# A change to a kernel

A Trainium2 kernel in Tile for eight cores. Each change is traced through the code before it is run; then its result is given, and at the end why.

## The inputs

From the reference program:

~~~python
D_MODEL = 1024
BATCH = 1
SEQ = 1024
DEPTH = 1
GRID_W = 64
CTX_LEN = 256
HEAD_DIM = 64
A_HEADS = 8
A_KV_HEADS = 2
A_GROUPS = A_HEADS // A_KV_HEADS
B_HEADS = 8
B_KV_HEADS = 2
B_GROUPS = B_HEADS // B_KV_HEADS
WINDOW = 128
BLOCK = 128
ROPE_THETA = 10000.0
D_FF = 2816
CONV_WIDTH = 3
LN_EPS = 1e-5
QK_EPS = 1e-6
N_MOD = 6
DEEPNORM_ALPHA = (2.0 * DEPTH) ** 0.25
DEEPNORM_BETA = (8.0 * DEPTH) ** -0.25
OFF_QA = 0
OFF_KA = OFF_QA + A_HEADS * HEAD_DIM
OFF_VA = OFF_KA + A_KV_HEADS * HEAD_DIM
OFF_QB = OFF_VA + A_KV_HEADS * HEAD_DIM
OFF_KB = OFF_QB + B_HEADS * HEAD_DIM
OFF_VB = OFF_KB + B_KV_HEADS * HEAD_DIM
OFF_GA = OFF_VB + B_KV_HEADS * HEAD_DIM
OFF_GB = OFF_GA + D_MODEL
IN_COLS = OFF_GB + D_MODEL
kernel_name = "hybrid_window_axial_gqa_convffn_dit_layer"
_drawn_inputs = setup_float32
def setup_float32(seed: int = 0) -> dict:
    key = jax.random.key(0)
    ks = jax.random.split(key, 24)
    f32 = jnp.float32
    def normal(k, shape, scale):
        return jax.random.normal(k, shape, f32) * scale
    L = DEPTH
    return {
        "x": normal(ks[0], (BATCH, SEQ, D_MODEL), 1.0),
        "c": normal(ks[1], (BATCH, D_MODEL), 1.0),
        "ctx": normal(ks[2], (BATCH, CTX_LEN, D_MODEL), 1.0),
        "c_ctx": normal(ks[3], (D_MODEL,), 1.0),
        "w_mod": normal(ks[4], (L, D_MODEL, N_MOD * D_MODEL), 0.5 * D_MODEL ** -0.5),
        "b_mod": normal(ks[5], (L, N_MOD * D_MODEL), 0.02),
        "w_in": normal(ks[6], (L, D_MODEL, IN_COLS), D_MODEL ** -0.5),
        "b_in": normal(ks[7], (L, IN_COLS), 0.02),
        "attn_sink": normal(ks[8], (L, A_HEADS), 0.5),
        "q_norm_g": 1.0 + normal(ks[9], (L, HEAD_DIM), 0.05),
        "k_norm_g": 1.0 + normal(ks[10], (L, HEAD_DIM), 0.05),
        "w_branch_a": normal(ks[11], (L, A_HEADS * HEAD_DIM, D_MODEL), (A_HEADS * HEAD_DIM) ** -0.5),
        "w_branch_b": normal(ks[12], (L, B_HEADS * HEAD_DIM, D_MODEL), (B_HEADS * HEAD_DIM) ** -0.5),
        "w_out": normal(ks[13], (L, D_MODEL, D_MODEL), DEEPNORM_BETA * D_MODEL ** -0.5),
        "ln1_g": 1.0 + normal(ks[14], (L, D_MODEL), 0.05),
        "ln1_b": normal(ks[15], (L, D_MODEL), 0.02),
        "w_up": normal(ks[16], (L, D_MODEL, 2 * D_FF), D_MODEL ** -0.5),
        "conv_w": normal(ks[17], (L, CONV_WIDTH, 2 * D_FF), CONV_WIDTH ** -0.5),
        "conv_b": normal(ks[18], (L, 2 * D_FF), 0.02),
        "w_down": normal(ks[19], (L, D_FF, D_MODEL), DEEPNORM_BETA * D_FF ** -0.5),
        "ln2_g": 1.0 + normal(ks[20], (L, D_MODEL), 0.05),
        "ln2_b": normal(ks[21], (L, D_MODEL), 0.02),
    }
def setup_float32(seed=0):
    import zlib
    import numpy as np
    out = dict(_drawn_inputs(seed))
    spreads = {}
    factors = {'ctx': 8.0,
     'c_ctx': 4.175,
     'b_mod': 6.204,
     'b_in': 8.0,
     'attn_sink': 8.0,
     'q_norm_g': 8.0,
     'k_norm_g': 8.0,
     'w_branch_a': 3.036,
     'ln1_b': 2.857,
     'conv_b': 8.0,
     'ln2_b': 2.756}
    for name, (base, spread) in spreads.items():
        noise = np.random.default_rng([zlib.crc32(name.encode()), seed]).standard_normal(out[name].shape)
        drawn = base * np.exp(spread * noise) if base else spread * noise
        out[name] = jnp.asarray(drawn.astype(out[name].dtype))
    for name, factor in factors.items():
        out[name] = (out[name] * factor).astype(out[name].dtype)
    return out
def setup_inputs():
    return {k: jnp.asarray(v).astype(jnp.bfloat16) for k, v in setup_float32(0).items()}
~~~

## The kernel

This version passes the check below.

~~~python
from contextlib import ExitStack
import ml_dtypes
import numpy as np
import concourse.bass as bass
import concourse.tile as tile
from concourse import mybir
F32 = mybir.dt.float32
F16 = mybir.dt.float16
BF16 = mybir.dt.bfloat16
ACT = mybir.ActivationFunctionType
ALU = mybir.AluOpType
AX = mybir.AxisListType
NC = 8
P = 128
D = 1024
KT = 8
FF = 2816
NFF = FF // P
CX = 32
NT = P + CX
ALPHA = 2.0 ** 0.25
LN_EPS = 1e-5
QK_EPS = 1e-6
NEG = -1.0e30
VO, CK, CV, SLOT = 256, 386, 450, 482
WIN = 386
DEPTH = 4
ALLCORES = ("core_a", "core_b", "hbm")
def input_shard_spec():
    return {
        "x": (None, ALLCORES, None),
        "ctx": (None, ALLCORES, None),
        "c": (None, ALLCORES),
        "c_ctx": (ALLCORES,),
        "w_mod": (None, ALLCORES, None),
    }
def _tables():
    pos = np.arange(1024)
    inv = 10000.0 ** (-np.arange(16, dtype=np.float64) / 16)
    d = np.arange(P) % 64
    ang = np.where(d[:, None] < 32, (pos // 64)[None, :], (pos % 64)[None, :]) * inv[d % 16][:, None]
    cos = np.cos(ang).astype(np.float16).reshape(P, NC, P).transpose(1, 0, 2)
    sin = np.sin(ang).astype(np.float16).reshape(P, NC, P).transpose(1, 0, 2)
    sel = np.zeros((NC, P, 2, NC), np.float16)
    for c in range(NC):
        if c > 0:
            sel[c, :, 1, c - 1] = 1
        if c < NC - 1:
            sel[c, :, 0, c + 1] = 1
    rope = np.concatenate([cos, sin, sel.reshape(NC, P, 2 * NC)], axis=2)
    i = np.arange(P)
    prev = np.where(i[None, :] >= i[:, None], 0.0, NEG)
    nxt = np.where(i[None, :] <= i[:, None], 0.0, NEG)
    full = np.full((P, P), NEG)
    masks = np.zeros((NC, P, 4, P), ml_dtypes.bfloat16)
    for c in range(NC):
        pm = prev if c > 0 else full
        nm = nxt if c < NC - 1 else full
        masks[c, :, 0], masks[c, :, 1], masks[c, :, 2], masks[c, :, 3] = pm, nm, pm.T, nm.T
    eye = np.eye(P)
    rot = np.zeros((P, P))
    for m in range(P):
        if m % 32 < 16:
            rot[m + 16, m] = -1.0
        else:
            rot[m - 16, m] = 1.0
    blk = (i[:, None] // 64 == i[None, :] // 64) / 64.0
    cst = np.concatenate([eye, -eye, rot, blk], axis=1).astype(np.float16)
    return rope.reshape(NC * P, -1), masks.reshape(NC * P, 4 * P), cst
def kernel(tc, ins, outs):
    nc = tc.nc
    pid = nc.partition_id()
    with tc.manual_schedule():
        _layer(tc, ins, outs[0], pid)
def _layer(tc, ins, out, pid):
    nc = tc.nc
    groups = [list(range(NC))]
    rope_np, mask_np, cst_np = _tables()
    rope_d = nc.inline_tensor(rope_np, name="rope_tab")
    mask_d = nc.inline_tensor(mask_np, name="mask_tab")
    cst_d = nc.inline_tensor(cst_np, name="cst_tab")
    x, ctx = ins["x"][0], ins["ctx"][0]
    w_mod, w_in = ins["w_mod"][0], ins["w_in"][0]
    w_up, w_down = ins["w_up"][0], ins["w_down"][0]
    def kp(ap):
        return ap.rearrange("(k p) c -> p k c", p=P)
    with ExitStack() as es:
        cp = es.enter_context(tc.sbuf_pool(name="cp", bufs=1))
        wp = es.enter_context(tc.sbuf_pool(name="wp", bufs=1))
        up = es.enter_context(tc.sbuf_pool(name="up", bufs=4))
        ap_ = es.enter_context(tc.sbuf_pool(name="ap", bufs=1))
        tp = es.enter_context(tc.sbuf_pool(name="tp", bufs=2))
        ps = es.enter_context(tc.psum_pool(name="ps", bufs=3))
        def st(shape=(P, 512), dt=F32):
            return ps.tile(list(shape), dt, name="st")
        def ob(shape=(P, 512), dt=F32):
            return ps.tile(list(shape), dt, name="ob", bufs=2)
        def mb_(shape=(P, 512), dt=F32):
            return ps.tile(list(shape), dt, name="mb")
        def order(inst, earlier, sync=False):
            for e_ in earlier:
                cls = mybir.DependencyClass.Sync if sync else mybir.DependencyClass.NoSync
                tc.add_manual_dep(inst.ins, e_.ins.name,
                                  mybir.DependencyInfo(cls, mybir.DependencyReason.DATA), reason="issue order")
            return inst
        SP, AQ = nc.sync, nc.scalar
        bulk = []
        def load(dst, src):
            i_ = SP.dma_start(out=dst, in_=src)
            if len(bulk) >= DEPTH:
                order(i_, [bulk[-DEPTH]], sync=True)
            bulk.append(i_)
            return i_
        class Gather:
            def __init__(self, *dsts):
                self.dsts, self.n = dsts, 0
                self.cm = tc.collective(replica_groups=groups, shared_outs=list(dsts), sems=len(dsts))
                self.cc = self.cm.__enter__()
            def send(self, dst, src):
                sem = self.cc.sems[self.n]
                inc = self.cc.remote_dma_broadcast_einops(dst, src, remote_sem=sem, repeat="R p f -> S p R f")
                self.cc.wait_inc(sem, inc, acquire=[self.dsts[self.n]])
                self.n += 1
                if self.n == len(self.dsts):
                    self.cm.__exit__(None, None, None)
        mall = cp.tile([P, NC, 32], F32, name="mall")
        ga = Gather(mall[:])
        cc2 = cp.tile([P, 2], BF16, name="cc2")
        AQ.dma_start(out=cc2[:, 0:1], in_=ins["c"].rearrange("o p -> p o"))
        AQ.dma_start(out=cc2[:, 1:2], in_=ins["c_ctx"].rearrange("(p o) -> p o", o=1))
        wm1 = up.tile([P, 2048], BF16, name="wup")
        for h in range(2):
            load(wm1[:, h * 1024:(h + 1) * 1024], w_mod[:, h * 1024:(h + 1) * 1024])
        cst = cp.tile([P, 4 * P], F16, name="cst")
        AQ.dma_start(out=cst[:], in_=cst_d[:, :])
        i16, ni16, rotm = cst[:, 0:P], cst[:, P:2 * P], cst[:, 2 * P:3 * P]
        rowsb = cp.tile([48, P], BF16, name="rowsb")
        AQ.dma_start(out=rowsb[:], in_=ins["b_mod"][0].rearrange("(k p) -> k p", p=P))
        xn = ap_.tile([P, D], BF16, name="xn")
        load(xn[:], x[:, :])
        cn = ap_.tile([CX, D], BF16, name="cn")
        load(cn[:], ctx[:, :])
        rows2 = cp.tile([54, P], BF16, name="rows2")
        b_in = ins["b_in"]
        SP.dma_start(out=rows2[0:28, :], in_=b_in[0].rearrange("(k p) -> k p", p=P))
        for r0, n_ in ((44, "q_norm_g"), (45, "k_norm_g")):
            SP.dma_start(out=rows2[r0:r0 + 1, :].rearrange("o (j d) -> o j d", j=2),
                         in_=ins[n_][:, :].unsqueeze(1).broadcast_to([1, 2, 64]))
        wkv = up.tile([P, KT, 2, 256], BF16, name="wup")
        wa = wp.tile([P, KT, 2, 512], BF16, name="wA")
        load(wkv[:, :, 1, :], kp(w_in)[:, :, 1280:1536])
        load(wkv[:, :, 0, :], kp(w_in)[:, :, 512:768])
        rope = cp.tile([P, 2 * P + 16], F16, name="rope")
        SP.dma_start(out=rope[:], in_=rope_d[bass.ds(pid * P, P), :])
        vb = cp.tile([P, 2, P], BF16, name="vb")
        SP.dma_start(out=vb[:, 0, :], in_=b_in[:, 640:768].broadcast_to([P, P]))
        SP.dma_start(out=vb[:, 1, :], in_=b_in[:, 1408:1536].broadcast_to([P, P]))
        for br, c0 in ((0, 768), (1, 0)):
            for h in range(2):
                load(wa[:, h * 4:(h + 1) * 4, br, :], kp(w_in)[:, h * 4:(h + 1) * 4, c0:c0 + 512])
        wg = wp.tile([P, KT, 2048], BF16, name="wB")
        def load_gate(h):
            return load(wg[:, :, h * 256:(h + 1) * 256], kp(w_in)[:, :, 1536 + h * 256:1792 + h * 256])
        ksrc = [ap_.tile([P, SLOT], F16, name="ksrc%d" % br) for br in range(2)]
        kall2 = ap_.tile([P, 2, NC, SLOT], F16, name="kall")
        kall = [kall2[:, br] for br in range(2)]
        vctx = ap_.tile([P, 2, 4, 65], F16, name="vctx")
        qall = ap_.tile([P, 2, 2, 4, P], F16, name="qall")
        mz = ap_.tile([P, 16, 65], F16, name="mz")
        vs = []
        for br in range(2):
            nc.vector.memset(ksrc[br][:], 0.0)
            for b_, n_ in ((0, P), (CK, CX)):
                nc.vector.memset(ksrc[br][64:65, b_:b_ + n_], 1.0)
                nc.vector.memset(ksrc[br][0:1, b_ + n_:b_ + 2 * n_], 1.0)
            vs.append(ksrc[br][:, VO:CK].rearrange("p (h c) -> p h c", c=65))
            nc.vector.memset(vs[br][:, :, 64:65], 1.0)
        nc.vector.memset(qall[:], 0.0)
        nc.vector.memset(mz[:], 0.0)
        epsq = cp.tile([P, 1], F32, name="epsq")
        nc.vector.memset(epsq[:], QK_EPS)
        epsz = cp.tile([P, 1], F32, name="epsz")
        nc.vector.memset(epsz[:], LN_EPS / ALPHA ** 2)
        epsl = cp.tile([P, 1], F32, name="epsl")
        nc.vector.memset(epsl[:], LN_EPS)
        onD = cp.tile([P, P], BF16, name="onD")
        nc.vector.memset(onD[:], 1.0 / D)
        nc.vector.memset(vctx[:, :, :, 64:65], 1.0)
        qa = [[qall[:, br, g] for g in range(2)] for br in range(2)]
        ib = cp.tile([P, P], BF16, name="ib")
        nc.gpsimd.tensor_copy(ib[:], i16)
        def warm(n, tile_, rhs):
            for _ in range(n):
                nc.tensor.matmul(tile_, onD[:], rhs, start=True, stop=True)
        nc.scalar.preload_act_table_set("natural_log_exp_and_others")
        th = cp.tile([P, 2], F32, name="th")
        nc.scalar.activation(th[:], cc2[:], ACT.Exp, scale=-1.0)
        AQ.dma_start(out=rows2[28:36, :], in_=ins["ln1_g"][0].rearrange("(k p) -> k p", p=P))
        AQ.dma_start(out=rows2[36:44, :], in_=ins["ln1_b"][0].rearrange("(k p) -> k p", p=P))
        for r0, c0 in ((46, 768), (50, 0)):
            AQ.dma_start(out=rows2[r0:r0 + 4, :].rearrange("j (g d) -> j g d", g=2),
                         in_=b_in[0, c0:c0 + 512].rearrange("(g j d) -> j g d", g=2, j=4))
        nc.vector.tensor_scalar(th[:], th[:], 1.0, None, ALU.add)
        nc.vector.reciprocal(th[:], th[:])
        sc = cp.tile([P, 2], F16, name="sc")
        nc.vector.tensor_tensor(sc[:], th[:], cc2[:], ALU.mult)
        pm = ob((P, 16, 2))
        for t in range(16):
            nc.tensor.matmul(pm[:, t, :], wm1[:, t * P:(t + 1) * P], sc[:], start=True, stop=True)
        msend = cp.tile([P, 32], F32, name="msend")
        nc.vector.tensor_copy(msend[:], pm[:].rearrange("p t c -> p (t c)"))
        ga.send(mall[:], msend[:])
        ga = Gather(kall[0], kall[1])
        xT = ap_.tile([P, KT, NT], F16, name="xT")
        tx = mb_((P, KT * P), BF16)
        for k in range(KT):
            nc.tensor.transpose(tx[:, k * P:(k + 1) * P], xn[:, k * P:(k + 1) * P], ib[:])
        nc.scalar.copy(xT[:, :, 0:P], tx[:].rearrange("p (k t) -> p k t", k=KT))
        tcx = mb_((P, KT * CX), BF16)
        for k in range(KT):
            nc.tensor.transpose(tcx[:, k * CX:(k + 1) * CX], cn[:, k * P:(k + 1) * P], ib[0:CX, 0:CX])
        nc.vector.tensor_copy(xT[:, :, P:NT], tcx[:].rearrange("p (k t) -> p k t", k=KT))
        tb = st((P, 48), BF16)
        nc.tensor.transpose(tb[:], rowsb[:], ib[0:48, 0:48])
        bmod = cp.tile([P, 48], F32, name="bmod")
        nc.vector.tensor_copy(bmod[:], tb[:])
        for b0 in (8, 32):
            nc.vector.tensor_scalar(bmod[:, b0:b0 + 8], bmod[:, b0:b0 + 8], 1.0, None, ALU.add)
        warm(5, st()[:], mz[:].rearrange("p a b -> p (a b)")[:, 0:512])
        t5 = st((P, 54), BF16)
        nc.tensor.transpose(t5[:], rows2[:], ib[0:54, 0:54])
        mod1 = cp.tile([P, 16, 2], F32, name="mod1")
        nc.vector.tensor_reduce(mod1[:].rearrange("p t c -> p (t c)"), mall[:].rearrange("p r f -> p f r"), AX.X, ALU.add)
        nc.vector.tensor_tensor(mod1[:], mod1[:], bmod[:, 0:16].unsqueeze(2).broadcast_to([P, 16, 2]), ALU.add)
        hT = ap_.tile([P, KT, NT], F16, name="hT")
        hct = tp.tile([P, KT, CX], F32, name="varp", bufs=1)
        nc.gpsimd.tensor_tensor(hct[:], xT[:, :, P:NT], mod1[:, 8:16, 1:2].broadcast_to([P, KT, CX]), ALU.mult)
        nc.gpsimd.tensor_tensor(hT[:, :, P:NT], hct[:], mod1[:, 0:8, 1:2].broadcast_to([P, KT, CX]), ALU.add)
        for k in range(KT):
            if k % 3 == 2:
                nc.scalar.activation(hT[:, k, 0:P], xT[:, k, 0:P], ACT.Identity,
                                     scale=mod1[:, 8 + k, 0:1], bias=mod1[:, k, 0:1])
            else:
                nc.vector.tensor_scalar(hT[:, k, 0:P], xT[:, k, 0:P], mod1[:, 8 + k, 0:1], mod1[:, k, 0:1],
                                        ALU.mult, ALU.add)
        hx = hT[:, :, 0:P]
        hc = hT[:, :, P:NT]
        vec = cp.tile([P, 54], F32, name="vec")
        nc.vector.tensor_copy(vec[:], t5[:])
        bin_, l1g, l1b = vec[:, 0:28], vec[:, 28:36], vec[:, 36:44]
        bq = vec[:, 46:54].rearrange("p (b j) -> p b j", b=2)
        cos, sin = rope[:, 0:P], rope[:, P:2 * P]
        cosg = cp.tile([P, 2, P], F16, name="cosg")
        rotg = cp.tile([P, 2, P], F16, name="rotg")
        def gains(j):
            nc.vector.tensor_scalar(rotg[:, j, :], rotm, vec[:, 44 + j:45 + j], None, ALU.mult)
            nc.vector.tensor_scalar(cosg[:, j, :], cos, vec[:, 44 + j:45 + j], None, ALU.mult)
        gains(1)
        pk = [ob((P, NT)), ob((P, NT))]
        pv, pvc = st((P, 256)), st((P, 2, CX))
        kt = tp.tile([P, 2, NT], F16, name="kt", bufs=1)
        sqk = tp.tile([P, NT], BF16, name="sqq", bufs=1)
        vk = tp.tile([P, NT], F32, name="varp", bufs=1)
        rk = tp.tile([P, NT], F16, name="rstd", bufs=1)
        ka, kb = tp.tile([P, 2, P], F16, name="ra"), tp.tile([P, 2, P], F16, name="rb")
        halves = ((0, slice(0, 64)), (1, slice(64, P)))
        def k_mm(br):
            for k in range(KT):
                nc.tensor.matmul(pk[br][:, 0:P], wkv[:, k, 1 - br, 0:P], hx[:, k, :], start=(k == 0), stop=(k == KT - 1))
            for k in range(KT):
                nc.tensor.matmul(pk[br][:, P:NT], wkv[:, k, 1 - br, 0:P], hc[:, k, :], start=(k == 0), stop=(k == KT - 1))
        def vc_mm(br):
            for k in range(KT):
                nc.tensor.matmul(pvc[:, br, :], wkv[:, k, 1 - br, P:256], hc[:, k, :], start=(k == 0), stop=(k == KT - 1))
        def v_out(br):
            nc.vector.tensor_tensor(vs[br][:, :, 0:64], pv[:, (1 - br) * P:(2 - br) * P].rearrange("p (h c) -> p h c", c=64),
                                    vb[:, 1 - br, :].rearrange("p (h c) -> p h c", c=64), ALU.add)
            b_ = 11 if br == 0 else 5
            nc.scalar.activation(ksrc[br][:, CV:CV + CX], pvc[:, br, :], ACT.Identity, bias=bin_[:, b_:b_ + 1])
        k_mm(0)
        for k in range(KT):
            nc.tensor.matmul(pv[:], hx[:, k, :], wkv[:, k, :, P:256], start=(k == 0), stop=(k == KT - 1))
        nc.vector.tensor_scalar(kt[:, 0, :], pk[0][:], bin_[:, 10:11], None, ALU.add)
        nc.scalar.activation(sqk[:], pk[0][:], ACT.Square, bias=bin_[:, 10:11])
        rpb, ssb, rpa = mb_((P, P)), mb_((P, NT)), mb_((P, P))
        nc.tensor.matmul(rpb[:], rotg[:, 1, :], kt[:, 0, 0:P], start=True, stop=True)
        nc.tensor.matmul(ssb[:], cst[:, 3 * P:4 * P], sqk[:], start=True, stop=True)
        nc.scalar.activation(vk[:], ssb[:], ACT.Ln, bias=epsq[:])
        nc.scalar.activation(rk[:], vk[:], ACT.Exp, scale=-0.5)
        for br in range(2):
            vc_mm(br)
        k_mm(1)
        nc.vector.tensor_tensor(ka[:, 0, :], kt[:, 0, 0:P], cosg[:, 1, :], ALU.mult)
        nc.vector.tensor_tensor(kb[:, 0, :], rpb[:], sin, ALU.mult)
        nc.vector.tensor_tensor(ka[:, 0, :], ka[:, 0, :], kb[:, 0, :], ALU.add)
        v_out(0)
        for g, s in halves:
            nc.vector.tensor_tensor(ksrc[0][s, g * P:(g + 1) * P], ka[s, 0, :], rk[s, 0:P], ALU.mult)
            klast = nc.vector.scalar_tensor_tensor(ksrc[0][s, CK + g * CX:CK + (g + 1) * CX], kt[s, 0, P:NT],
                                                   vec[s, 45:46], rk[s, P:NT], ALU.mult, ALU.mult)
        ga.send(kall[0], ksrc[0][:])
        nc.vector.tensor_scalar(kt[:, 1, :], pk[1][:], bin_[:, 4:5], None, ALU.add)
        nc.tensor.matmul(rpa[:], rotm, kt[:, 1, 0:P], start=True, stop=True)
        nc.vector.tensor_tensor(ka[:, 1, :], kt[:, 1, 0:P], cos, ALU.mult)
        for g, s in halves:
            nc.scalar.copy(ksrc[1][s, CK + g * CX:CK + (g + 1) * CX], kt[s, 1, P:NT])
        v_out(1)
        nc.vector.tensor_tensor(kb[:, 1, :], rpa[:], sin, ALU.mult)
        for g, s in halves:
            nc.vector.tensor_tensor(ksrc[1][s, g * P:(g + 1) * P], ka[s, 1, :], kb[s, 1, :], ALU.add)
        ga.send(kall[1], ksrc[1][:])
        order(load_gate(4), [klast], sync=True)
        for h in (5, 6, 7, 0, 1, 2, 3):
            load_gate(h)
        wm2 = up.tile([P, 4096], BF16, name="wup")
        for h in range(2):
            load(wm2[:, h * 2048:(h + 1) * 2048], w_mod[:, 2048 + h * 2048:4096 + h * 2048])
        mask = cp.tile([P, 4, P], BF16, name="mask")
        SP.dma_start(out=mask[:], in_=mask_d[bass.ds(pid * P, P), :])
        sinkb = cp.tile([P, 8], BF16, name="sinkb")
        SP.dma_start(out=sinkb[:], in_=ins["attn_sink"][:, :].broadcast_to([P, 8]))
        rows3 = cp.tile([P, 2, P], BF16, name="rows3")
        cwr = ins["conv_w"][0].rearrange("t (k p) -> (t k) p", p=P)
        SP.dma_start(out=rows3[0:88, 0, :], in_=cwr[0:88, :])
        SP.dma_start(out=rows3[0:44, 1, :], in_=cwr[88:132, :])
        SP.dma_start(out=rows3[44:88, 1, :], in_=ins["conv_b"][0].rearrange("(k p) -> k p", p=P))
        wba = wp.tile([P, 4, D], BF16, name="wba")
        wbb = wp.tile([P, 4, D], BF16, name="wbb")
        wo = wp.tile([P, KT, D], BF16, name="wo")
        for w_, n_ in ((wbb, "w_branch_b"), (wba, "w_branch_a")):
            for h in range(2):
                load(w_[:, h * 2:h * 2 + 2], kp(ins[n_][0])[:, h * 2:h * 2 + 2])
        for h in range(4):
            load(wo[:, h * 2:h * 2 + 2], kp(ins["w_out"][0])[:, h * 2:h * 2 + 2])
        gains(0)
        hbg = cp.tile([P, 16], F32, name="hbg")
        nc.vector.tensor_scalar(hbg[:], vec[:, 12:28], 0.5, None, ALU.mult)
        f2 = lambda z: z.rearrange("p j t -> p (j t)")
        tg = ap_.tile([P, 16, P], F16, name="tg")
        def gate_mm(dst, m):
            for k in range(KT):
                nc.tensor.matmul(dst, wg[:, k, m * P:(m + 1) * P], hx[:, k, :], start=(k == 0), stop=(k == KT - 1))
        def gate_act(src, m):
            nc.scalar.activation(tg[:, m, :], src, ACT.Tanh, scale=0.5, bias=hbg[:, m:m + 1])
        qts = []
        for br in range(2):
            pq = ob()
            wv = wa[:, :, br, :].rearrange("p k (g j d) -> p k j g d", g=2, j=4)
            for j in range(4):
                for k in range(KT):
                    for g in range(2):
                        nc.tensor.matmul(pq[g * 64:(g + 1) * 64, j * P:(j + 1) * P], wv[:, k, j, g, :], hx[:, k, :],
                                         start=(k == 0), stop=(k == KT - 1))
            qt = tp.tile([P, 512], F16, name="qt")
            for j in range(4):
                nc.scalar.activation(qt[:, j * P:(j + 1) * P], pq[:, j * P:(j + 1) * P], ACT.Identity,
                                     bias=bq[:, br, j:j + 1])
            if br == 0:
                sqq = tp.tile([P, 512], BF16, name="sqq", bufs=1)
                nc.scalar.activation(sqq[:], qt[:], ACT.Square)
            qts.append(qt)
        v3 = lambda z: z.rearrange("p (j t) -> p j t", j=4)
        ssq, rpq = st(), st()
        nc.tensor.matmul(ssq[:], cst[:, 3 * P:4 * P], sqq[:], start=True, stop=True)
        vq = tp.tile([P, 512], F32, name="varp", bufs=1)
        rq = tp.tile([P, 512], F16, name="rstd", bufs=1)
        nc.scalar.activation(vq[:], ssq[:], ACT.Ln, bias=epsq[:])
        rqi = nc.scalar.activation(rq[:], vq[:], ACT.Exp, scale=-0.5)
        nc.scalar.preload_act_table_set("exp_and_others")
        for br in range(2):
            ct, rt = ((cosg[:, 0, :], rotg[:, 0, :]), (cos, rotm))[br]
            if br == 1:
                rpq = st()
            nc.tensor.matmul(rpq[:], rt, qts[br][:], start=True, stop=True)
            a = tp.tile([P, 512], F16, name="ra")
            b = tp.tile([P, 512], F16, name="rb")
            nc.vector.tensor_tensor(v3(a[:]), v3(qts[br][:]), ct.unsqueeze(1).broadcast_to([P, 4, P]), ALU.mult)
            nc.vector.tensor_tensor(v3(b[:]), v3(rpq[:]), sin.unsqueeze(1).broadcast_to([P, 4, P]), ALU.mult)
            if br == 0:
                nc.vector.tensor_tensor(a[:], a[:], b[:], ALU.add)
            for g in range(2):
                s = slice(g * 64, g * 64 + 64)
                if br == 0:
                    nc.vector.tensor_tensor(f2(qa[br][g][s]), a[s, :], rq[s, :], ALU.mult)
                else:
                    nc.vector.tensor_tensor(f2(qa[br][g][s]), a[s, :], b[s, :], ALU.add)
        shp = [P, KT, 2, 256]
        chunks = []
        def load_up(ch, w_):
            for gv in range(2):
                load(w_[:, :, gv, :], kp(w_up)[:, :, gv * FF + ch * 256:gv * FF + (ch + 1) * 256])
            chunks.append(w_)
        load_up(0, up.tile(shp, BF16, name="wup"))
        wu3 = wp.tile([P, 3] + shp[1:], BF16, name="wA")
        for ch in range(1, 4):
            load_up(ch, wu3[:, ch - 1])
        for ch in range(4, 6):
            load_up(ch, up.tile(shp, BF16, name="wup"))
        mall2 = cp.tile([P, NC, 32], F32, name="mall2")
        ga = Gather(mall2[:])
        kwin = ap_.tile([P, 2, WIN], F16, name="kwin")
        for n, off in ((0, 7), (1, 1)):
            nc.gpsimd.dma_start(out=kwin[:, n, :], in_=kall[1][:, bass.ds((pid + off) % 8, 1), 0:WIN])
        kcx = [ap_.tile([P, 3, 2 * P], F16, name="kcx%d" % br) for br in range(2)]
        spread = lambda br: (kcx[br][:].rearrange("p c (r t) -> p c r t", t=CX),
                             kall[br][:, :, CK:SLOT].rearrange("p r (c t) -> p c r t", t=CX))
        nc.scalar.copy(*spread(0))
        nc.gpsimd.tensor_copy(*spread(1))
        mx = cp.tile([P, 8, 3], F32, name="mx")
        oT = ap_.tile([P, 8, P], F16, name="oT")
        on = ap_.tile([P, 2, 8, 64], F16, name="on")
        den = cp.tile([P, 2, 8], F32, name="den")
        sink = cp.tile([P, 8], F32, name="sink")
        sk8 = cp.tile([P, 8], F32, name="sk8")
        def rows(br, g):
            pr = ob((P, 4, P))
            row = 64 if g == 0 else 0
            for j in range(4):
                nc.tensor.matmul(pr[0:65, j, :], mz[:, br * 8 + g * 4 + j, :], ni16, start=True, stop=True)
            nc.scalar.copy(qa[br][g][row:row + 1], pr[row:row + 1])
        def max_b(g):
            q_ = qa[0][g]
            hs = slice(g * 4, g * 4 + 4)
            for j in range(4):
                for h in range(2):
                    pt = mb_()
                    nc.tensor.matmul(pt[:], q_[:, j, :], kall[0][:, h * 4:(h + 1) * 4, g * P:(g + 1) * P], start=True, stop=True)
                    nc.vector.tensor_reduce(mx[:, g * 4 + j, h:h + 1], pt[:], AX.X, ALU.max)
                    yield
            for jj in range(2):
                pt = mb_((P, 2, 256))
                for j in range(2):
                    nc.tensor.matmul(pt[:, j, :], q_[:, jj * 2 + j, :], kcx[0][:, g, :], start=True, stop=True)
                nc.vector.tensor_reduce(mx[:, g * 4 + jj * 2:g * 4 + jj * 2 + 2, 2], pt[:], AX.X, ALU.max)
                yield
            nc.vector.tensor_reduce(mz[:, hs, 64 if g == 0 else 0], mx[:, hs, :], AX.X, ALU.max)
        def max_a(g):
            q_ = qa[1][g]
            hs = slice(g * 4, g * 4 + 4)
            for j in range(4):
                pt = mb_((P, 320))
                win = pt[:, 0:256].rearrange("p (n t) -> p n t", n=2)
                nc.tensor.matmul(win, q_[:, j, :], kwin[:, :, g * P:(g + 1) * P], start=True, stop=False)
                nc.tensor.matmul(win, ib[:], mask[:, 0:2, :], start=False, stop=True)
                nc.tensor.matmul(pt[:, 256:320], q_[:, j, :], kcx[1][:, g, 0:64], start=True, stop=True)
                nc.vector.tensor_reduce(mx[:, g * 4 + j, 0:1], pt[:], AX.X, ALU.max)
                yield
                pt = mb_((P, 320))
                nc.tensor.matmul(pt[:, 0:P], q_[:, j, :], ksrc[1][:, g * P:(g + 1) * P], start=True, stop=True)
                nc.tensor.matmul(pt[:, P:320], q_[:, j, :], kcx[1][:, g, 64:256], start=True, stop=True)
                nc.vector.tensor_reduce(mx[:, g * 4 + j, 1:2], pt[:], AX.X, ALU.max)
                yield
            nc.vector.tensor_copy(mx[:, hs, 2], sk8[:, hs])
            nc.vector.tensor_reduce(mz[:, 8 + g * 4:12 + g * 4, 64 if g == 0 else 0], mx[:, hs, :], AX.X, ALU.max)
        def attend(br, g):
            q_ = qa[br][g].rearrange("p j t -> p (j t)")
            vcol = slice(VO + g * 65, VO + g * 65 + 65)
            tiles = []
            if br == 0:
                for r_ in range(NC):
                    tiles.append((kall[0][:, r_, g * P:(g + 1) * P], kall[0][:, r_, vcol], None))
            else:
                tiles.append((ksrc[1][:, g * P:(g + 1) * P], vs[1][:, g, :], None))
            for t in range(2):
                tiles.append((kcx[br][:, g, t * P:(t + 1) * P], vctx[:, t, (1 - br) * 2 + g, :], None))
            if br == 1:
                for n in range(2):
                    tiles.append((kwin[:, n, g * P:(g + 1) * P], kwin[:, n, vcol], n))
            po = ob((P, 4, 65))
            nt = len(tiles)
            pts = []
            def pvmm(i):
                for j in range(4):
                    nc.tensor.matmul(po[:, j, :], pts[i][:, j * P:(j + 1) * P], tiles[i][1],
                                     start=(i == 0 and j == 0), stop=(i == nt - 1), skip_group_check=True)
            for i, (k_, v_, n) in enumerate(tiles):
                s_ = st()
                nc.tensor.matmul(s_[:], k_, q_, start=True, stop=(n is None))
                if n is not None:
                    nc.tensor.matmul(s_[:].rearrange("p (j t) -> p j t", j=4), ib[:],
                                     mask[:, 2 + n, :].unsqueeze(1).broadcast_to([P, 4, P]), start=False, stop=True)
                pt = tp.tile([P, 512], F16, name="pt", bufs=4)
                nc.scalar.activation(pt[:], s_[:], ACT.Exp, scale=0.125)
                pts.append(pt)
                if i > 1:
                    pvmm(i - 2)
                yield
            pvmm(nt - 2)
            pvmm(nt - 1)
            hs = slice(g * 4, g * 4 + 4)
            dn = den[:, br, hs]
            if br == 1:
                es_ = tp.tile([P, 4], F32, name="es")
                mcol = mz[:, 8 + g * 4:12 + g * 4, 64 if g == 0 else 0]
                nc.vector.scalar_tensor_tensor(es_[:], mcol, -0.125, sink[:, hs], ALU.mult, ALU.add)
                nc.scalar.activation(es_[:], es_[:], ACT.Exp)
                nc.vector.tensor_tensor(dn, po[:, :, 64], es_[:], ALU.add)
                nc.vector.reciprocal(dn, dn)
            else:
                nc.vector.reciprocal(dn, po[:, :, 64])
            nc.vector.tensor_tensor(on[:, br, hs, :], po[:, :, 0:64], dn.unsqueeze(2).broadcast_to([P, 4, 64]), ALU.mult)
            yield
        def weave(main, side, every):
            n_ = 0
            for _ in main:
                n_ += 1
                if n_ % every == 0:
                    next(side, None)
            for _ in side:
                pass
        def chain(*gs):
            for g_ in gs:
                yield from g_
        def gates_into(tile_, m0, n_):
            for mm in range(n_):
                gate_mm(tile_[:, mm * P:(mm + 1) * P], m0 + mm)
                yield
            for mm in range(n_):
                gate_act(tile_[:, mm * P:(mm + 1) * P], m0 + mm)
        def vctx_out(br):
            tv = mb_((P, 2, P), F16)
            for t in range(2):
                nc.tensor.transpose(tv[:, t, :], kcx[br][:, 2, t * P:(t + 1) * P], i16)
            nc.scalar.copy(vctx[:, :, (1 - br) * 2:(2 - br) * 2, 0:64], tv[:].rearrange("p t (h d) -> p t h d", h=2))
        for _ in max_b(0):
            pass
        rows(0, 0)
        vctx_out(0)
        weave(attend(0, 0), max_b(1), 1)
        rows(0, 1)
        nc.vector.tensor_copy(sink[:], sinkb[:])
        nc.vector.tensor_scalar(sk8[:], sink[:], 8.0, None, ALU.mult)
        vctx_out(1)
        weave(attend(0, 1), chain(max_a(0), gates_into(mb_(), 8, 4)), 1)
        rows(1, 0)
        pm2 = ob((P, 32))
        for t in range(32):
            nc.tensor.matmul(pm2[:, t:t + 1], wm2[:, t * P:(t + 1) * P], sc[:, 0:1], start=True, stop=True)
        msend2 = cp.tile([P, 32], F32, name="msend2")
        nc.vector.tensor_copy(msend2[:], pm2[:])
        ga.send(mall2[:], msend2[:])
        eall = cp.tile([P, NC, KT, 2], F16, name="eall")
        ga = Gather(eall[:])
        mg = ap_.tile([P, KT, P], F16, name="kwin2")
        ma = ap_.tile([P, KT, P], F16, name="xn")
        fl = lambda z: z.rearrange("p k t -> p (k t)")
        def branch(br):
            w_, g0 = ((wbb, 8), (wba, 0))[br]
            to = mb_((P, 512), F16)
            for j in range(4):
                nc.tensor.transpose(to[:, j * P:(j + 1) * P], on[:, br, 2 * j:2 * j + 2, :].rearrange("p h d -> p (h d)"), i16)
            nc.scalar.copy(oT[:, br * 4:br * 4 + 4, :].rearrange("p j t -> p (j t)"), to[:])
            yield
            dst = ma if br == 0 else mg
            for h in range(4):
                pbr = mb_((P, 2, P))
                for m in (2 * h, 2 * h + 1):
                    for j in range(4):
                        nc.tensor.matmul(pbr[:, m % 2, :], w_[:, j, m * P:(m + 1) * P], oT[:, br * 4 + j, :],
                                         start=(j == 0), stop=(j == 3))
                ks = slice(2 * h, 2 * h + 2)
                nc.vector.scalar_tensor_tensor(dst[:, ks, :], tg[:, g0 + 2 * h:g0 + 2 * h + 2, :], 1.0, pbr[:],
                                               ALU.add, ALU.mult)
                if br == 1:
                    nc.vector.tensor_tensor(mg[:, ks, :], mg[:, ks, :], ma[:, ks, :], ALU.add)
                yield
        weave(attend(1, 0), chain(max_a(1), gates_into(mb_(), 12, 4)), 1)
        rows(1, 1)
        weave(attend(1, 1), chain(gates_into(mb_(), 0, 4), branch(0)), 1)
        for _ in gates_into(mb_(), 4, 4):
            pass
        load_up(6, up.tile(shp, BF16, name="wup"))
        wu4 = wp.tile([P, 4] + shp[1:], BF16, name="wB")
        for ch in range(7, 11):
            load_up(ch, wu4[:, ch - 7])
        for _ in branch(1):
            pass
        mod2 = cp.tile([P, 32], F32, name="mod2")
        nc.vector.tensor_reduce(mod2[:], mall2[:].rearrange("p r f -> p f r"), AX.X, ALU.add)
        nc.vector.tensor_tensor(mod2[:], mod2[:], bmod[:, 16:48], ALU.add)
        gate1, shift2, scale2, gate2 = (mod2[:, i_ * 8:(i_ + 1) * 8] for i_ in range(4))
        g1h = cp.tile([P, KT], F32, name="g1h")
        nc.vector.tensor_scalar(g1h[:], gate1, 0.5 / ALPHA, None, ALU.mult)
        g2x = ap_.tile([P, KT, P], F16, name="cn")
        nc.gpsimd.tensor_copy(g2x[:], gate2.unsqueeze(2).broadcast_to([P, KT, P]))
        z = ap_.tile([P, KT, P], F16, name="z")
        sqz = ap_.tile([P, KT, P], BF16, name="on")
        pstat = st((P, 2, P))
        def stats(m):
            nc.tensor.matmul(pstat[:, 0, :], onD[:], z[:, m, :], start=(m == 0), stop=False, skip_group_check=True)
            nc.tensor.matmul(pstat[:, 1, :], onD[:], sqz[:, m, :], start=False, stop=(m == KT - 1), skip_group_check=True)
        for m in range(KT):
            py = mb_((P, P))
            for k in range(KT):
                nc.tensor.matmul(py[:], wo[:, k, m * P:(m + 1) * P], mg[:, k, :], start=(k == 0), stop=(k == KT - 1))
            nc.vector.scalar_tensor_tensor(z[:, m, :], py[:], g1h[:, m:m + 1], xT[:, m, 0:P], ALU.mult, ALU.add)
            nc.scalar.activation(sqz[:, m, :], z[:, m, :], ACT.Square)
            if m > 2:
                stats(m - 3)
        nc.scalar.preload_act_table_set("natural_log_exp_and_others")
        gs2 = cp.tile([P, KT], F32, name="gs2")
        nc.vector.tensor_tensor(gs2[:], scale2, l1g, ALU.mult)
        bs2 = cp.tile([P, KT], F32, name="bs2")
        nc.vector.tensor_tensor(bs2[:], scale2, l1b, ALU.mult)
        nc.vector.tensor_tensor(bs2[:], bs2[:], shift2, ALU.add)
        for m in range(KT - 3, KT):
            stats(m)
        warm(12, ob()[:], oT[:, 0:4, :].rearrange("p j t -> p (j t)"))
        mean16 = ap_.tile([P, P], F16, name="mean16")
        nc.vector.tensor_copy(mean16[:], pstat[:, 0, :])
        msq = ap_.tile([P, P], F32, name="msq")
        nc.scalar.activation(msq[:], pstat[:, 0, :], ACT.Square)
        var = ap_.tile([P, P], F32, name="var")
        nc.vector.tensor_tensor(var[:], pstat[:, 1, :], msq[:], ALU.subtract)
        nc.scalar.activation(var[:], var[:], ACT.Ln, bias=epsz[:])
        rst = ap_.tile([P, P], F16, name="rst")
        nc.scalar.activation(rst[:], var[:], ACT.Exp, scale=-0.5)
        h2 = ap_.tile([P, KT, 130], F16, name="h2")
        esend = cp.tile([P, KT, 2], F16, name="esend")
        ze = cp.tile([P, KT, 2], F32, name="ze")
        eb = lambda v: v[:, 0:P:P - 1].unsqueeze(1).broadcast_to([P, KT, 2])
        fb = lambda v: v[:].unsqueeze(2).broadcast_to([P, KT, 2])
        mb = lambda v: v[:].unsqueeze(1).broadcast_to([P, 4, P])
        nc.vector.tensor_tensor(ze[:], z[:, :, 0:P:P - 1], eb(mean16), ALU.subtract)
        nc.vector.tensor_tensor(z[:, 0:4, :], z[:, 0:4, :], mb(mean16), ALU.subtract)
        nc.vector.tensor_tensor(ze[:], ze[:], eb(rst), ALU.mult)
        nc.vector.tensor_tensor(ze[:], ze[:], fb(gs2), ALU.mult)
        nc.vector.tensor_tensor(esend[:], ze[:], fb(bs2), ALU.add)
        ga.send(eall[:].rearrange("p r k s -> p r (k s)"), esend[:].rearrange("p k s -> p (k s)"))
        x1 = ap_.tile([P, KT, P], F16, name="hT")
        ag = cp.tile([P, 2, KT], F32, name="ag")
        for h in range(2):
            ks = slice(h * 4, h * 4 + 4)
            if h == 1:
                nc.vector.tensor_tensor(z[:, ks, :], z[:, ks, :], mb(mean16), ALU.subtract)
            nc.vector.tensor_tensor(z[:, ks, :], z[:, ks, :], mb(rst), ALU.mult)
            for k in range(h * 4, h * 4 + 4):
                if h == 0:
                    nc.scalar.activation(h2[:, k, 1:129], z[:, k, :], ACT.Identity, scale=gs2[:, k:k + 1], bias=bs2[:, k:k + 1])
                else:
                    nc.vector.tensor_scalar(h2[:, k, 1:129], z[:, k, :], gs2[:, k:k + 1], bs2[:, k:k + 1], ALU.mult, ALU.add)
        nc.vector.tensor_scalar(ag[:, 0, :], l1g, ALPHA, None, ALU.mult)
        nc.vector.tensor_scalar(ag[:, 1, :], l1b, ALPHA, None, ALU.mult)
        for k in range(KT):
            nc.gpsimd.tensor_scalar(x1[:, k, :], z[:, k, :], ag[:, 0, k:k + 1], ag[:, 1, k:k + 1], ALU.mult, ALU.add)
        wd = []
        for k0, n_, nm in ((0, 4, "wbb"), (4, 4, "wba"), (8, 8, "wo")):
            w_ = wp.tile([P, n_, D], BF16, name=nm)
            for k in range(k0, k0 + n_, 2):
                load(w_[:, k - k0:k - k0 + 2], kp(w_down)[:, k:k + 2])
            wd += [w_[:, i_] for i_ in range(n_)]
        gb2 = ap_.tile([P, 2, D], BF16, name="gb2")
        load(gb2[:, 0, :], ins["ln2_g"][:, :].broadcast_to([P, D]))
        load(gb2[:, 1, :], ins["ln2_b"][:, :].broadcast_to([P, D]))
        cvw = cp.tile([P, 2, 88], F32, name="cvw")
        for j in range(2):
            t6 = mb_((P, 88), BF16)
            nc.tensor.transpose(t6[:], rows3[0:88, j, :], ib[0:88, 0:88])
            nc.vector.tensor_copy(cvw[:, j, :], t6[:])
        w0, w1, w2, cb = cvw[:, 0, 0:44], cvw[:, 0, 44:88], cvw[:, 1, 0:44], cvw[:, 1, 44:88]
        actT = ap_.tile([P, NFF, P], F16, name="kall")
        n_up = [0]
        def bank(shape, dt=F32):
            n_up[0] += 1
            return (mb_, st, ob, mb_, st, mb_, st, ob)[n_up[0] % 8](shape, dt)
        def up_mm(m, pu, cols, hcols):
            w_ = chunks[m // 2]
            cs = slice((m % 2) * P, (m % 2) * P + P)
            for gv in range(2):
                for k in range(KT):
                    nc.tensor.matmul(pu[:, gv, cols], w_[:, k, gv, cs], h2[:, k, hcols], start=(k == 0), stop=(k == KT - 1))
        pend = []
        def conv(m, pu):
            tt = []
            for gv in range(2):
                c_ = gv * NFF + m
                t_ = tp.tile([P, P], F32, name=("cva", "cvb")[gv], bufs=3)
                nc.scalar.activation(t_[:], pu[:, gv, 1:129], ACT.Identity, scale=w1[:, c_:c_ + 1], bias=cb[:, c_:c_ + 1])
                tt.append(t_)
            for o_, wt in ((0, w0), (2, w2)):
                for gv in range(2):
                    c_ = gv * NFF + m
                    t_ = tt[gv]
                    nc.vector.scalar_tensor_tensor(t_[:], pu[:, gv, o_:o_ + P], wt[:, c_:c_ + 1], t_[:], ALU.mult, ALU.add)
            pend.append((m, tt))
        def finish():
            m, tt = pend.pop(0)
            sg = tp.tile([P, P], F32, name="sg")
            nc.scalar.activation(sg[:], tt[0][:], ACT.Silu)
            nc.gpsimd.tensor_tensor(actT[:, m, :], sg[:], tt[1][:], ALU.mult)
        EARLY = 5
        held = []
        for m in range(EARLY):
            pu = bank((P, 2, 130))
            up_mm(m, pu, slice(1, 129), slice(1, 129))
            held.append(pu)
        hal = cp.tile([P, 2, KT, NC], F16, name="hal")
        sel = rope[:, 2 * P:2 * P + 16].rearrange("p (s r) -> p s r", s=2)
        for s_ in range(2):
            nc.vector.tensor_tensor(hal[:, s_], eall[:, :, :, s_].rearrange("p r k -> p k r"),
                                    sel[:, s_, :].unsqueeze(1).broadcast_to([P, KT, NC]), ALU.mult)
            col = 129 if s_ == 0 else 0
            with nc.allow_low_precision("one non-zero term"):
                nc.vector.tensor_reduce(h2[:, :, col], hal[:, s_], AX.X, ALU.add)
        for m in range(EARLY):
            up_mm(m, held[m], slice(0, 130, 129), slice(0, 130, 129))
        for m in range(EARLY):
            conv(m, held[m])
            if m > 0:
                finish()
        x1n = ap_.tile([P, D], F16, name="xn")
        g2b = ap_.tile([P, D], F16, name="mz")
        for m in range(EARLY, NFF):
            pu = bank((P, 2, 130))
            up_mm(m, pu, slice(0, 130), slice(0, 130))
            conv(m, pu)
            finish()
            if m in (8, 9):
                hs = slice((m - 8) * 512, (m - 7) * 512)
                tx = bank((P, 512), F16)
                for k in range(4):
                    nc.tensor.transpose(tx[:, k * P:(k + 1) * P], x1[:, (m - 8) * 4 + k, :], i16)
                nc.scalar.copy(x1n[:, hs], tx[:])
            if m in (10, 11):
                hs = slice((m - 10) * 512, (m - 9) * 512)
                pg2 = bank((P, 512))
                for k in range(4):
                    nc.tensor.matmul(pg2[:, k * P:(k + 1) * P], g2x[:, (m - 10) * 4 + k, :], i16, start=True, stop=True)
                nc.scalar.copy(g2b[:, hs], pg2[:])
            if m == 15:
                for k0, n_ in ((16, 4), (20, 2)):
                    w_ = up.tile([P, n_, D], BF16, name="wup")
                    for k in range(k0, k0 + n_, 2):
                        load(w_[:, k - k0:k - k0 + 2], kp(w_down)[:, k:k + 2])
                    wd += [w_[:, i_] for i_ in range(n_)]
        finish()
        nc.scalar.preload_act_table_set("natural_log_exp_and_others")
        fall = wp.tile([P, NC, D], BF16, name="wA")
        ga = Gather(fall[:])
        z2 = ap_.tile([P, D], F32, name="tg")
        cuts = (0, 512, 896, 1024)
        stt = cp.tile([P, 3, 6], F32, name="stt")
        for h in range(3):
            hs = slice(cuts[h], cuts[h + 1])
            pd = mb_((P, cuts[h + 1] - cuts[h]))
            for k in range(NFF):
                nc.tensor.matmul(pd[:], actT[:, k, :], wd[k][:, hs], start=(k == 0), stop=(k == NFF - 1))
            nc.vector.tensor_tensor(z2[:, hs], pd[:], g2b[:, hs], ALU.mult)
            nc.vector.tensor_tensor(z2[:, hs], z2[:, hs], x1n[:, hs], ALU.add)
            nc.vector.bn_stats(stt[:, h, :], z2[:, hs])
        mv = cp.tile([P, 2], F32, name="mv")
        nc.vector.bn_aggr(mv[:], stt[:].rearrange("p a b -> p (a b)"))
        r2 = cp.tile([P, 1], F32, name="r2")
        nc.scalar.activation(r2[:], mv[:, 1:2], ACT.Ln, bias=epsl[:])
        nc.scalar.activation(r2[:], r2[:], ACT.Exp, scale=-0.5)
        fin = ap_.tile([P, D], BF16, name="oT")
        n2 = ap_.tile([P, D], F16, name="z")
        for h in range(2):
            hs = slice(h * 512, h * 512 + 512)
            nc.vector.tensor_scalar(n2[:, hs], z2[:, hs], mv[:, 0:1], r2[:], ALU.subtract, ALU.mult)
            nc.vector.tensor_tensor(n2[:, hs], n2[:, hs], gb2[:, 0, hs], ALU.mult)
            nc.vector.tensor_tensor(fin[:, hs], n2[:, hs], gb2[:, 1, hs], ALU.add)
        ga.send(fall[:], fin[:])
        SP.dma_start(out=out[0].rearrange("(r p) d -> p r d", p=P), in_=fall[:])
~~~

## The check

Each version is built for the chip and then run in the instruction-level simulator with its race detector on. The run must end, and the outputs must be finite and agree with the reference within bounds. A version can fail by a data race, a semaphore race, a deadlock, NaN or inf, wrong values, a read of memory that it has not written, or a refusal by the build. The simulator fills memory that was never written with NaN and refuses most reads of bytes that still belong to an earlier tile. Tile gives a tile its slot at its first write; tiles of one tag take their slots in the order in which the code first writes them, while other ready work may be reordered; a deadlock over slots is found when the kernel is built.

## Change 1, to the kernel above

~~~diff
--- before.py
+++ after.py
@@ -500,39 +500,61 @@
                 nc.vector.reciprocal(dn, po[:, :, 64])
             nc.vector.tensor_tensor(on[:, br, hs, :], po[:, :, 0:64], dn.unsqueeze(2).broadcast_to([P, 4, 64]), ALU.mult)
             yield
-        def weave(main, side, every):
-            n_ = 0
-            for _ in main:
-                n_ += 1
-                if n_ % every == 0:
-                    next(side, None)
-            for _ in side:
-                pass
-        def chain(*gs):
-            for g_ in gs:
-                yield from g_
-        def gates_into(tile_, m0, n_):
-            for mm in range(n_):
-                gate_mm(tile_[:, mm * P:(mm + 1) * P], m0 + mm)
+        def gates(m0, n_):
+            for m in range(m0, m0 + n_):
+                pg = mb_((P, P))
+                for k in range(KT):
+                    nc.tensor.matmul(pg[:], wg[:, k, m * P:(m + 1) * P], hx[:, k, :], start=(k == 0), stop=(k == KT - 1))
+                nc.scalar.activation(tg[:, m, :], pg[:], ACT.Tanh, scale=0.5, bias=hbg[:, m:m + 1])
                 yield
-            for mm in range(n_):
-                gate_act(tile_[:, mm * P:(mm + 1) * P], m0 + mm)
+        def run(g_, n_=1000):
+            for _ in range(n_):
+                if next(g_, g_) is g_:
+                    break
+        def one(f, *args):
+            f(*args)
+            yield
         def vctx_out(br):
             tv = mb_((P, 2, P), F16)
             for t in range(2):
                 nc.tensor.transpose(tv[:, t, :], kcx[br][:, 2, t * P:(t + 1) * P], i16)
             nc.scalar.copy(vctx[:, :, (1 - br) * 2:(2 - br) * 2, 0:64], tv[:].rearrange("p t (h d) -> p t h d", h=2))
-        for _ in max_b(0):
-            pass
+        gb_, ga_ = gates(8, 8), gates(0, 8)
+        m0, m1, m2, m3 = max_b(0), max_b(1), max_a(0), max_a(1)
+        a0, a1, a2, a3 = attend(0, 0), attend(0, 1), attend(1, 0), attend(1, 1)
+        run(m0, 3)
+        for _ in range(4):
+            run(m0, 2)
+            run(gb_, 1)
+        run(m0)
         rows(0, 0)
         vctx_out(0)
-        weave(attend(0, 0), max_b(1), 1)
-        rows(0, 1)
+        run(m1, 3)
+        for i in range(10):
+            run(a0, 1)
+            run(m1, 1)
+            if i == 7:
+                run(gb_, 1)
+            if i == 8:
+                rows(0, 1)
         nc.vector.tensor_copy(sink[:], sinkb[:])
         nc.vector.tensor_scalar(sk8[:], sink[:], 8.0, None, ALU.mult)
+        run(a0)
         vctx_out(1)
-        weave(attend(0, 1), chain(max_a(0), gates_into(mb_(), 8, 4)), 1)
-        rows(1, 0)
+        run(m2, 2)
+        for i in range(10):
+            run(a1, 1)
+            if i < 6:
+                run(m2, 1)
+            elif i == 8:
+                run(m2)
+                rows(1, 0)
+            else:
+                run(gb_, 1)
+        run(m2)
+        run(m3, 1)
+        run(a1)
+        run(m3, 2)
         pm2 = ob((P, 32))
         for t in range(32):
             nc.tensor.matmul(pm2[:, t:t + 1], wm2[:, t * P:(t + 1) * P], sc[:, 0:1], start=True, stop=True)
@@ -564,11 +586,22 @@
                 if br == 1:
                     nc.vector.tensor_tensor(mg[:, ks, :], mg[:, ks, :], ma[:, ks, :], ALU.add)
                 yield
-        weave(attend(1, 0), chain(max_a(1), gates_into(mb_(), 12, 4)), 1)
+        for i in range(5):
+            run(a2, 1)
+            run(m3, 1)
+        run(m3)
+        run(gb_)
+        run(a2)
+        run(ga_, 1)
         rows(1, 1)
-        weave(attend(1, 1), chain(gates_into(mb_(), 0, 4), branch(0)), 1)
-        for _ in gates_into(mb_(), 4, 4):
-            pass
+        run(ga_, 2)
+        br0 = branch(0)
+        for i in range(5):
+            run(a3, 1)
+            run(ga_, 1)
+        run(a3)
+        run(br0)
+        run(ga_)
         load_up(6, up.tile(shp, BF16, name="wup"))
         wu4 = wp.tile([P, 4] + shp[1:], BF16, name="wB")
         for ch in range(7, 11):
~~~

### Trace

1. The hunks, in diff order.
 - Hunk 1a removes `weave`, `chain` and `gates_into`. It adds `gates` (one `mb_((P, P))` PSUM tile per m, writing `tg[:, m, :]`), `run`, and the unused `one`.
 - Hunk 1b creates the generators `gb_`, `ga_`, `m0..m3`, `a0..a3` and reorders max, rows, attend and gates for branch 0 and the start of branch 1. Tags: `mb` (3 banks), `ob` (2), `st` (3), `pt` (4 SBUF slots). Buffers: `mx`, `mz`, `qall`, `tg`, `on`.
 - Hunk 2 replaces the last two weaves with a2, a3, the rest of m3 and of the gates, `rows(1, 1)` and `branch(0)`.

2. Names. Is any removed helper still called? `weave`, `chain` and `gates_into` occur only in lines that the diff deletes. `gate_mm` and `gate_act` stay defined and unused. `gates(m0, n_)` has its own `m0`, so the outer `m0 = max_b(0)` does not reach it. `ga_` is not `ga`, the Gather object. `run` stops when `next(g_, g_) is g_`; these generators yield None, so only exhaustion returns the object, and a later `run` on a finished generator does nothing. The names resolve.

3. `gates`. Eight matmuls go into `pg`, with start at k=0 and stop at k=7. Then Tanh with `scale=0.5` and `bias=hbg[:, m:m+1]` writes `tg[:, m, :]`, as `gate_mm` and `gate_act` did. A [128,128] F32 output is 512 bytes per partition, within one 2 KiB bank, and ScalarE may read PSUM. The tile is written and read before the yield, so no `mb` bank stays open across yields; the old form held one over several. Tanh and Exp share `exp_and_others`, which the Trainium skill's ScalarE page lists, and the preload of that set is earlier in the code.

4. Are the gate weights loaded for the earlier reads? `gb_` starts at m=8, column 1024 of `wg`, which is `load_gate(4)`, the first gate load issued. Those loads wait on `klast` and on earlier loads only, nothing from the attention phase. `hbg` and `hx` are written above. No cycle arises here.

5. m0 counts. `max_b` yields 4*2+2 = 10 times and does its last reduce into `mz` on the 11th `next`. `run(m0, 3)` gives 3; four trips of 2 reach 5, 7, 9, then the 10th yield and the 11th `next`. So `mz[:, 0:4, 64]` is written in the fourth trip, before `rows(0, 0)`. `gb_` advances 4, m=8..11.

6. m1 within a0. `run(m1, 3)` gives 3. Trip i=0 makes 4, i=6 makes 10, and i=7 is the 11th `next`, the final reduce into `mz[:, 4:8, 0]`. `rows(0, 1)` comes at i=8, after it. Could that write of `qa[0][1]` disturb a score read? m1 has finished its matmuls on `qa[0][1]`, a0 reads only `qa[0][0]`, and a1 begins later. The row is therefore placed between its maximum and its use.

7. a0 itself. Ten tiles give ten yields, all used by the loop; `run(a0)` then emits `pvmm(8)`, `pvmm(9)`, the reciprocal and the write of `on[:, 0, 0:4]`. `vctx_out(0)` precedes the loop and fills the `vctx` heads 2 and 3, of which it reads head 2. `sink` and `sk8` come before `run(a0)` and ahead of m2.

8. m2 within a1. `max_a` yields 8 times, with the last copy and reduce on the 9th `next`. `run(m2, 2)` plus i=0..5 gives 8. At i=6 and 7 `gb_` advances, at i=8 `run(m2)` writes `mz[:, 8:12, 64]` and `rows(1, 0)` follows, at i=9 `gb_` advances again. `gb_` total is 4+1+3 = 8, m=8..15. `sk8` is already written when m2 reads it. `vctx_out(1)` is ahead of any attend of branch 1.

9. Shared `mx`. m2 overwrites `mx[:, 0:4, :]`; m0 had reduced those long before. m3 overwrites `mx[:, 4:8, :]` from `run(m3, 1)` on; m1 ended at a0's i=7. m2 and m3 use disjoint halves, and m2 is complete first. All three columns are rewritten before each final reduce: 0 and 1 by the j loop, 2 by the `sk8` copy.

10. The two `ob` banks, where `rows` now falls inside an open attend. Does the second tile ever lack a bank? First writes in order: pr(0,0), po a0 at i=2, pr(0,1) at i=8, po a1 at i=2, pr(1,0) at i=8, `pm2`, po a2, pr(1,1), po a3. With banks 0 and 1 alternating: pr00 in 0, po0 in 1, pr01 in 0, po1 in 1, pr10 in 0, pm2 in 1, po2 in 0, pr11 in 1, po3 in 0. Each reuse comes after the reader that releases the previous holder: pr's copy, `on` for po, and `msend2` for pm2. po1 takes bank 1 only after `run(a0)` was emitted. At most two tiles are live, so there is no slot cycle.

11. Does a start flag in `rows` clear the partial sums of po? The PSUM page of the Trainium skill confines the clearing to the bank written, and pr lies in the other bank. The `start` at i=0, j=0 for po is unaffected by the gates and maxima between, which are in `mb` banks.

12. `pt` and `st`. Attends never overlap: a0 is drained before a1's first tile, a1 before a2, a2 before a3. Within one attend, pt i needs slot i-4, whose `pvmm` was emitted at step i-2. `s_` is consumed by its Exp at once.

13. Hunk 2. m3 has 3 yields before it, 5 in the loop, 8 in all; `run(m3)` writes `mz[:, 12:16, 0]` before `rows(1, 1)`. a2 has five tiles, then `run(a2)` finishes; its `qa[1][0]` row came from `rows(1, 0)`. `ga_` runs 1+2+5 = 8, m=0..7. a3 follows `rows(1, 1)`. `br0` reads `on[:, 0]`, finished by a0 and a1, and `tg` 8..15, finished by `gb_`; `oT` halves are disjoint. `branch(1)` later reads `on[:, 1]` and `tg` 0..7, both complete.

14. Reused storage. `wu4` takes `wB` after every gate matmul is emitted, chunk 6 takes `wm2`'s slot after `pm2`, and `x1` takes `hT` much later. Gathers and DMA issue lines are not moved among themselves.

15. Weighing. The riskiest new access is `rows(0, 1)` and `rows(1, 0)` inside an open attend: bank count in step 10, producer count in steps 6 and 8 (m1 ends at i=7, `run(m2)` immediately before). Every other count closes, and the arithmetic is unchanged. The forecast is a pass.

Verdict before the run: it passes the check (chance of passing: 94 in 100).

### Result

The version passed the check.

## Why change 1 passed

A near version produced NaN or inf:

~~~text
concourse.bass_interp.WorkerFailure: Worker process crashed during simulation: 1 (exit code 1), 2 (exit code 1), 3 (exit code 1), 4 (exit code 1), 5 (exit code 1), 6 (exit code 1), 7 (exit code 1), 8 (exit code 1)
Worker 1 raised bass_rust.NonfiniteError: the PE array's copy of I-1078's weights has 3881 nonfinite elements, 23.687744140625%
(The other workers' errors are in this exception's `raised`, and on stderr.)
~~~

From that version to this one:

~~~diff
--- before.py
+++ after.py
@@ -548,4 +548,5 @@
                 run(m2, 1)
             elif i == 8:
+                run(m2)
                 rows(1, 0)
             else:
~~~

The easiest place to break was `rows(1, 0)` at trip `i == 8` of the a1 loop. `max_a` yields 8 times, and only the 9th `next` runs its last reduce, which writes `mz[:, 8:12, 64]`. `run(m2, 2)` plus trips 0 to 5 make 8. The added `run(m2)` supplies the 9th before `rows(1, 0)` transposes `mz` through `ni16` into row 64 of `qa[1][0]`.

In the near version that reduce was first emitted by the `run(m2)` after the loop. `rows(1, 0)` therefore read the zeros of `nc.vector.memset(mz[:], 0.0)`, defined bytes, so no unwritten read was reported. Row 64 held 0 instead of minus the maximum, and a2 took `ACT.Exp, scale=0.125` of unshifted scores into the F16 `pt`. A score above about 88.7 takes that Exp past 65504, the largest F16 value, and gives inf.

`pt` is the stationary operand in `pvmm`, a 128 by 128 block of 16384 elements; 3881 of them is the message's 23.69 percent. That I-1078 is such a matmul of a2 is likely; the message names no tile. The deciding rule is Tile's: a dependency follows the order in which the code issues the accesses, so a reader issued before the writer takes the older value.

On a chip. No chip run of this version is shown, and a pass in the simulator leaves that open.

The trace in hindsight. The forecast was right. Step 8 decided it: 2+6 = 8 yields, the reduce on the 9th `next`, `run(m2)` before `rows(1, 0)`. Step 15 named the same line as the guard. Recounting gives the same totals: 11 calls for m0 by the fourth trip, m1's 11th at `i=7`, m3 1+2+5 = 8 before its closing `run(m3)`, `gb_` 4+1+3 = 8, `ga_` 1+2+5 = 8. The pass shows, for the simulator, that the two-bank `ob` order of step 10 and the slot reuse of step 14 bring no deadlock or race; it does not show the alternation of banks that step 10 assumed.

To carry over. When generators are interleaved by hand, count the `next` calls up to each consumer and check that the code after the last yield has run; in a buffer that was already written, a consumer issued earlier silently reads the older value, here a zero softmax shift.
